# A change to a kernel

A Trainium2 kernel in Tile for eight cores. Each change is traced through the code before it is run; then its result is given, and at the end why.

## The inputs

From the reference program:

~~~python
D_MODEL = 1024
BATCH = 1
SEQ = 1024
DEPTH = 2
GRID_W = 64
CTX_LEN = 256
CONV_W = 256
FOUR_GROUPS = 4
FOUR_GROUP_DIM = 64
FOUR_W = FOUR_GROUPS * FOUR_GROUP_DIM
N_HEADS = 8
N_KV = 2
GROUP = N_HEADS // N_KV
HEAD_DIM = 64
ATT_W = N_HEADS * HEAD_DIM
KV_W = N_KV * HEAD_DIM
MIX_W = CONV_W + FOUR_W + ATT_W
Q_START = 3 * CONV_W + FOUR_W
K_START = Q_START + ATT_W
V_START = K_START + KV_W
PROJ_W = V_START + KV_W
AXIS_DIM = HEAD_DIM // 2
ROPE_THETA = 10000.0
Q_BLOCK = 128
D_FF = 4 * D_MODEL
N_MOD = 6
EPS = 1e-6
kernel_name = "hybrid_conv_fourier_gqa_dit_block"
_drawn_inputs = setup_float32
def setup_float32(seed: int = 0) -> dict:
    key = jax.random.key(0)
    ks = jax.random.split(key, 20)
    f32 = jnp.float32
    D = D_MODEL
    nrm = lambda k, shp, s: jax.random.normal(k, shp, f32) * s
    return {
        "x": nrm(ks[0], (BATCH, SEQ, D), 1.0),
        "c": nrm(ks[1], (BATCH, D), 1.0),
        "ctx": nrm(ks[2], (BATCH, CTX_LEN, D), 1.0),
        "c_ctx": nrm(ks[3], (D,), 1.0),
        "w_ada": nrm(ks[4], (DEPTH, D, N_MOD * D), D ** -0.5),
        "b_ada": nrm(ks[5], (DEPTH, N_MOD * D), 0.01),
        "w_in": nrm(ks[6], (DEPTH, D, PROJ_W), D ** -0.5),
        "conv_w": nrm(ks[7], (DEPTH, 3, CONV_W), 3 ** -0.5),
        "q_gain": 1.0 + nrm(ks[8], (DEPTH, HEAD_DIM), 0.02),
        "k_gain": 1.0 + nrm(ks[9], (DEPTH, HEAD_DIM), 0.02),
        "w_out": nrm(ks[10], (DEPTH, MIX_W, D), MIX_W ** -0.5),
        "g_pre_mix": 1.0 + nrm(ks[11], (DEPTH, D), 0.02),
        "g_post_mix": 1.0 + nrm(ks[12], (DEPTH, D), 0.02),
        "g_pre_ffn": 1.0 + nrm(ks[13], (DEPTH, D), 0.02),
        "g_post_ffn": 1.0 + nrm(ks[14], (DEPTH, D), 0.02),
        "w_ffn_up": nrm(ks[15], (DEPTH, D, D_FF), D ** -0.5),
        "w_ffn_down": nrm(ks[16], (DEPTH, D_FF, D), D_FF ** -0.5),
    }
def setup_float32(seed=0):
    import zlib
    import numpy as np
    out = dict(_drawn_inputs(seed))
    spreads = {}
    factors = {'ctx': 5.126,
     'b_ada': 2.731,
     'q_gain': 8.0,
     'k_gain': 8.0,
     'g_pre_mix': 2.96,
     'g_post_mix': 4.04,
     'g_pre_ffn': 4.285,
     'g_post_ffn': 4.328}
    for name, (base, spread) in spreads.items():
        noise = np.random.default_rng([zlib.crc32(name.encode()), seed]).standard_normal(out[name].shape)
        drawn = base * np.exp(spread * noise) if base else spread * noise
        out[name] = __import__('jax').numpy.asarray(drawn.astype(out[name].dtype))
    for name, factor in factors.items():
        out[name] = (out[name] * factor).astype(out[name].dtype)
    return out
def setup_inputs():
    return {k: jnp.asarray(v).astype(jnp.bfloat16) for k, v in setup_float32(0).items()}
~~~

## The kernel

This version passes the check below. Parts that the changes do not touch are left out, as marked.

~~~python
import numpy as np
import ml_dtypes
import concourse.bass as bass
from concourse import mybir
BF = mybir.dt.bfloat16
F32 = mybir.dt.float32
AF = mybir.ActivationFunctionType
ALU = mybir.AluOpType
AX = mybir.AxisListType
NC = 8
D = 1024
NL = 128
NX = 32
T = NL + NX
KT = D // 128
CORES = ("core_a", "core_b", "hbm")
GROUPS = [list(range(NC))]
EPS = 1e-6
def input_shard_spec():
    return {
        "x": (None, CORES, None),
        "ctx": (None, CORES, None),
        "c": (None, CORES),
        "c_ctx": (CORES,),
        "w_ada": (None, CORES, None),
    }
def _tables():
    ident = np.eye(128)
    ones = np.full((128, 128), 1.0 / D)
    blk = np.kron(np.eye(2), np.full((64, 64), 1.0 / 64))
    r64 = np.zeros((64, 64))
    for a in range(2):
        for i in range(16):
            r64[a * 32 + 16 + i, a * 32 + i] = -1.0
            r64[a * 32 + i, a * 32 + 16 + i] = 1.0
    rot = np.kron(np.eye(2), r64)
    n = np.arange(64)
    ang = 2 * np.pi * ((n[:, None] * n[None, :]) % 64) / 64
    c64 = np.kron(np.eye(2), np.cos(ang) / 8)
    s64 = np.kron(np.eye(2), -np.sin(ang) / 8)
    const = np.concatenate([ident, ones, blk, rot, c64, s64], axis=1)
    rope = np.zeros((NC, 128, 2 * T + 16))
    inv = 1.0 / (10000.0 ** (np.arange(0, 32, 2) / 32.0))
    for r in range(NC):
        tok = r * NL + np.arange(NL)
        pos = np.stack([tok // 64, tok % 64], 0)
        ang = np.repeat(pos[:, None, :] * inv[None, :, None], 2, axis=0)
        ang = np.stack([pos[0][None] * inv[:, None]] * 2 + [pos[1][None] * inv[:, None]] * 2, 0)
        ang = ang.reshape(64, NL)
        ang = np.concatenate([ang, ang], 0)
        rope[r, :, 0:NL] = np.cos(ang)
        rope[r, :, NL:T] = 1.0
        rope[r, :, T:T + NL] = np.sin(ang)
        if r > 0:
            rope[r, :, 2 * T + r - 1] = 1.0
        if r < NC - 1:
            rope[r, :, 2 * T + 8 + r + 1] = 1.0
    dft = np.zeros((NC, 128, 8 * 256 + 128))
    for r in range(NC):
        l = np.arange(1024)
        s = r * NL + np.arange(NL)
        ang = 2 * np.pi * ((l[:, None] * s[None, :]) % 1024) / 1024
        tab = np.concatenate([np.cos(ang), np.sin(ang)], 1) / 32
        dft[r, :, 0:2048] = tab.reshape(8, 128, 256).transpose(1, 0, 2).reshape(128, 2048)
        l = np.arange(256)
        s = r * NX + np.arange(NX)
        ang = 2 * np.pi * ((l[:, None] * s[None, :]) % 256) / 256
        tab = np.concatenate([np.cos(ang), np.sin(ang)], 1) / 16
        dft[r, :, 2048:] = tab.reshape(2, 128, 64).transpose(1, 0, 2).reshape(128, 128)
    bf = ml_dtypes.bfloat16
    return const.astype(bf), rope.astype(np.float32), dft.astype(bf)
def kernel(tc, ins, outs):
# ... lines 73 to 75 left out
    const_d = nc.inline_tensor(const_np, name="k_const")
    rope_d = nc.inline_tensor(rope_np, name="k_rope")
    dft_d = nc.inline_tensor(dft_np, name="k_dft")
    pid = nc.scalar.partition_id()
    PE, V, S, G = nc.tensor, nc.vector, nc.scalar, nc.gpsimd
    with (
        tc.sbuf_pool(name="cst", bufs=1) as cst,
        tc.sbuf_pool(name="wp", bufs=12) as wp,
        tc.sbuf_pool(name="act", bufs=1) as act,
        tc.psum_pool(name="psA", bufs=3) as psA,
        tc.psum_pool(name="psB", bufs=2) as psB,
    ):
        def A(dt=F32):
            return psA.tile([128, 1024], dt, name="A", tag="A")
        def B(dt=F32):
            return psB.tile([128, 512], dt, name="B", tag="B")
        S.preload_act_table_set("natural_log_exp_and_others")
        p1 = cst.tile([96, 128], BF, name="p1")
        p2 = cst.tile([82, 128], BF, name="p2")
        xt = cst.tile([128, 1024], BF, name="xt")
        ct = cst.tile([NX, 1024], BF, name="ct")
        const = cst.tile([128, 768], BF, name="const")
        rope = cst.tile([128, 2 * T + 16], F32, name="rope")
        dft = cst.tile([128, 8 * 256 + 128], BF, name="dft")
        S.dma_start(out=p2[80:81, :], in_=ins["c"][:, :])
        S.dma_start(out=p2[81:82, :], in_=ins["c_ctx"][:].unsqueeze(0))
        nc.sync.dma_start(out=const[:], in_=const_d[:, :])
        for i, n in enumerate(["g_pre_mix", "g_post_mix", "g_pre_ffn", "g_post_ffn"]):
            S.dma_start(out=p2[16 * i:16 * i + 16, :], in_=ins[n][:, :].rearrange("l (k p) -> (l k) p", p=128))
        S.dma_start(out=p2[64:76, :], in_=ins["conv_w"][:, :, :].rearrange("l t (k p) -> (l t k) p", p=128))
        for i, n in enumerate(["q_gain", "k_gain"]):
            for h in range(2):
                S.dma_start(out=p2[76 + 2 * i:78 + 2 * i, 64 * h:64 * h + 64], in_=ins[n][:, :])
        wad = []
        def load_ada(l, c0, n):
            t = wp.tile([128, 4096], BF, name="w", tag="w")
            nc.sync.dma_start(out=t[:, 0:n], in_=ins["w_ada"][l, :, c0:c0 + n])
            wad.append((l, c0, n, t))
        def w_ada(l, j):
            for ll, c0, n, t in wad:
                if ll == l and c0 <= 128 * j < c0 + n:
                    return t[:, 128 * j - c0:128 * j - c0 + 128]
        load_ada(0, 0, 2048)
        nc.sync.dma_start(out=xt[:], in_=ins["x"][0])
        nc.sync.dma_start(out=ct[:], in_=ins["ctx"][0])
        nc.sync.dma_start(out=p1[:], in_=ins["b_ada"][:, :].rearrange("l (k p) -> (l k) p", p=128))
        S.dma_start(out=rope[:], in_=rope_d[bass.ds(pid, 1)].rearrange("a p f -> (a p) f"))
        S.dma_start(out=dft[:], in_=dft_d[bass.ds(pid, 1)].rearrange("a p f -> (a p) f"))
        ident = const[:, 0:128]
        ones = const[:, 128:256]
        blk = const[:, 256:384]
        rotm = const[:, 384:512]
        c64 = const[:, 512:640]
        s64 = const[:, 640:768]
        cosT = rope[:, 0:T]
# ... lines 131 to 133 left out
        eps = cst.tile([128, 1], F32, name="eps")
        V.memset(eps[:], EPS)
        wq = {}
        loads = []
        def wchunk(key, aps):
            t = wp.tile([128, 4096], BF, name="w", tag="w")
            for dst, src in aps(t):
                loads.append(nc.sync.dma_start(out=dst, in_=src))
            wq[key] = t
        def load_in(l):
            for c in range(4):
                wchunk(("in", l, c), lambda t, c=c: [(
                    t[:, 0:3584].rearrange("p (k f) -> p k f", k=2),
                    ins["w_in"][l, 256 * c:256 * c + 256, :].rearrange("(k p) f -> p k f", p=128))])
        def load_out(l):
            wchunk(("out", l, 0), lambda t: [(
                t[:].rearrange("p (k f) -> p k f", k=4),
                ins["w_out"][l, 0:512, :].rearrange("(k p) f -> p k f", p=128))])
            wchunk(("out", l, 1), lambda t: [(
                t[64 * g:64 * g + 64, :].rearrange("p (k f) -> p k f", k=4),
                ins["w_out"][l, 512 + 256 * g:768 + 256 * g, :].rearrange("(k p) f -> p k f", p=64)) for g in range(2)])
        def load_up(l):
            for k in range(8):
                wchunk(("up", l, k), lambda t, k=k: [(t[:], ins["w_ffn_up"][l, 128 * k:128 * k + 128, :])])
        def load_down(l):
            for c in range(8):
                wchunk(("down", l, c), lambda t, c=c: [(
                    t[:].rearrange("p (k f) -> p k f", k=4),
                    ins["w_ffn_down"][l, 512 * c:512 * c + 512, :].rearrange("(k p) f -> p k f", p=128))])
        def w_in(l, k, c0, n):
            return wq[("in", l, k // 2)][:, (k % 2) * 1792 + c0:(k % 2) * 1792 + c0 + n]
        def w_out(l, k, m):
            return wq[("out", l, k // 4)][:, (k % 4) * 1024 + m * 128:(k % 4) * 1024 + m * 128 + 128]
        def w_up(l, k, m):
            return wq[("up", l, k)][:, m * 128:m * 128 + 128]
        def w_down(l, k, c0, n):
            return wq[("down", l, k // 4)][:, (k % 4) * 1024 + c0:(k % 4) * 1024 + c0 + n]
        load_in(0)
        load_ada(0, 2048, 4096)
        load_out(0)
        parT = cst.tile([128, 82], F32, name="parT")
        badaT = cst.tile([128, 96], F32, name="badaT")
        b = B(BF)
        PE.transpose(b[:, 0:82], p2[:], ident[0:82, 0:82])
        V.tensor_copy(parT[:], b[:, 0:82])
        b = B(BF)
        PE.transpose(b[:, 0:96], p1[:], ident[0:96, 0:96])
        S.copy(badaT[:], b[:, 0:96])
        sg = cst.tile([128, 2], F32, name="sg")
        sc = cst.tile([128, 2], BF, name="sc")
        S.activation(sg[:], parT[:, 80:82], AF.Exp, scale=-1.0)
        V.tensor_scalar(out=sg[:], in0=sg[:], scalar1=1.0, scalar2=None, op0=ALU.add)
        V.reciprocal(sg[:], sg[:])
        V.tensor_tensor(out=sc[:], in0=sg[:], in1=parT[:, 80:82], op=ALU.mult)
        adaA = cst.tile([128, 32], F32, name="adaA")
        adaB = cst.tile([128, 160], F32, name="adaB")
        gA = cst.tile([128, NC, 32], F32, name="gA")
        gB = cst.tile([128, NC, 160], F32, name="gB")
        mod = [cst.tile([128, 48, 2], F32, name=f"mod{l}") for l in range(2)]
        def ada_mm(ps, l, j0, j1, off):
            for j in range(j0, j1):
                PE.matmul(ps[:, off + 2 * (j - j0):off + 2 * (j - j0) + 2], w_ada(l, j),
                          sc[:], start=True, stop=True)
        b = B()
        ada_mm(b, 0, 0, 16, 0)
        V.tensor_copy(adaA[:], b[:, 0:32])
        def gather(cc, sem, pairs):
            inc = 0
            for dst, src, pat in pairs:
                inc += cc.remote_dma_broadcast_einops(dst, src, remote_sem=sem, repeat=pat)
            return inc
        with tc.collective(replica_groups=GROUPS, shared_outs=[gA[:]], sems=1) as cc:
            inc = gather(cc, cc.sems[0], [(gA[:], adaA[:], "R p f -> S p R f")])
            cc.wait_inc(cc.sems[0], inc, acquire=[gA[:]])
        def ada_fold(dst, src, bias):
            V.tensor_reduce(dst, src, AX.X, ALU.add)
            V.tensor_tensor(out=dst, in0=dst, in1=bias, op=ALU.add)
        ada_fold(mod[0][:, 0:16, :], gA[:].rearrange("p r (j c) -> p j c r", c=2),
                 badaT[:, 0:16].unsqueeze(2).to_broadcast([128, 16, 2]))
        def par(row):
            return parT[:, row:row + 8].unsqueeze(2).to_broadcast([128, 8, 2])
        coef = {}
        def make_scale(l, name, j, row):
            t = cst.tile([128, 8, 2], F32, name=f"{name}{l}")
            V.scalar_tensor_tensor(out=t[:], in0=mod[l][:, 8 * j:8 * j + 8, :], scalar=1.0, in1=par(row + 8 * l),
                                   op0=ALU.add, op1=ALU.mult)
            coef[(name, l)] = t
        def make_gate(l, name, j, row):
            t = cst.tile([128, 8, 2], F32, name=f"{name}{l}")
            V.tensor_tensor(out=t[:], in0=mod[l][:, 8 * j:8 * j + 8, :], in1=par(row + 8 * l), op=ALU.mult)
            coef[(name, l)] = t
        make_scale(0, "A1", 1, 0)
        xres = act.tile([128, KT, T], F32, name="xres")
        sq = act.tile([128, KT, T], BF, name="sq")
        xr = act.tile([128, KT, T], BF, name="xr")
        h = act.tile([128, KT, T], BF, name="h")
        yg = act.tile([128, KT, T], BF, name="yg")
        lnt = act.tile([128, T], F32, name="lnt")
        rs = act.tile([128, 4, T], F32, name="rs")
        b = A(BF)
        for k in range(KT):
            PE.transpose(b[:, 128 * k:128 * k + 128], xt[:, 128 * k:128 * k + 128], ident)
        V.tensor_copy(xres[:, :, 0:NL], b[:, 0:1024].rearrange("p (k t) -> p k t", k=8))
        b = B(BF)
# ... lines 238 to 240 left out
        def square(n):
            S.activation(sq[:, :, 0:n], xres[:, :, 0:n], AF.Square)
        def rstd(n):
            p = B()
            for k in range(KT):
                PE.matmul(p[:, 0:n], ones, sq[:, k, 0:n], start=(k == 0), stop=(k == 7))
            S.activation(lnt[:, 0:n], p[:, 0:n], AF.Ln, bias=eps[:])
            r = B()
            S.activation(r[:, 0:n], lnt[:, 0:n], AF.Exp, scale=-0.5)
            return r
        def modulated(l, name, j, n):
            square(n)
            r = rstd(n)
            V.tensor_tensor(out=xr[:, :, 0:n], in0=xres[:, :, 0:n],
                            in1=r[:, 0:n].unsqueeze(1).to_broadcast([128, KT, n]), op=ALU.mult)
            a = coef[(name, l)]
            for k in range(KT):
                for i, (lo, hi) in enumerate([(0, NL), (NL, n)]):
                    if lo < hi:
                        V.tensor_scalar(out=h[:, k, lo:hi], in0=xr[:, k, lo:hi], scalar1=a[:, k, i:i + 1],
                                        scalar2=mod[l][:, 8 * j + k, i:i + 1], op0=ALU.mult, op1=ALU.add)
        def post_norm(l, name, n, gemm):
            g = coef[(name, l)]
            for half in range(2):
                p = A()
                pv = p[:].rearrange("p (m f) -> p m f", m=4)
                for mi in range(4):
                    gemm(pv[:, mi, 0:n], 4 * half + mi)
                S.activation(sq[:, 4 * half:4 * half + 4, 0:n], pv[:, :, 0:n], AF.Square)
                for mi in range(4):
                    m = 4 * half + mi
                    for i, (lo, hi) in enumerate([(0, NL), (NL, n)]):
                        if lo < hi:
                            V.tensor_scalar(out=yg[:, m, lo:hi], in0=pv[:, mi, lo:hi], scalar1=g[:, m, i:i + 1],
                                            scalar2=None, op0=ALU.mult)
            r = rstd(n)
            for half in range(2):
                p = A()
                pv = p[:].rearrange("p (m f) -> p m f", m=4)[:, :, 0:n]
                sl = slice(4 * half, 4 * half + 4)
                V.tensor_tensor(out=pv, in0=yg[:, sl, 0:n], in1=r[:, 0:n].unsqueeze(1).to_broadcast([128, 4, n]),
                                op=ALU.mult)
                V.tensor_tensor(out=xres[:, sl, 0:n], in0=xres[:, sl, 0:n], in1=pv, op=ALU.add)
        att_tiles = {}
        def alloc_layer(l):
            d = {}
            for g in range(2):
                d["kL", g] = act.tile([128, NC, NL], BF, name=f"kL{l}{g}")
                d["kC", g] = act.tile([128, NC, NX], BF, name=f"kC{l}{g}")
# ... lines 290 to 293 left out
            d["v"] = act.tile([128, NC, 130], BF, name=f"v{l}")
            d["vcT"] = act.tile([128, NC, NX], BF, name=f"vcT{l}")
            d["f"] = act.tile([128, NC, 256], BF, name=f"f{l}")
            d["z"] = act.tile([128, NC, 8], BF, name=f"z{l}")
            if l == 0:
                d["fcT"] = act.tile([128, 2, NC, NX], BF, name=f"fcT{l}")
            return d
        lay = [alloc_layer(0)] * 2
        qa = [act.tile([128, 4, NL], BF, name=f"qa{g}") for g in range(2)]
        qc = [act.tile([128, 4, NX], BF, name=f"qc{g}") for g in range(2)]
# ... lines 304 to 307 left out
        kT = act.tile([128, T], BF, name="kT")
        vf = act.tile([128, 130 + 256], BF, name="vf")
        G.memset(vf[:, 64:65], 1.0)
        G.memset(vf[:, 129:130], 1.0)
        cT = act.tile([128, 3, NX], BF, name="cT")
        zed = act.tile([128, 2, 4], BF, name="zed")
        vC = act.tile([128, 2, 130], BF, name="vC")
        G.memset(vC[:, :, 64:65], 1.0)
        G.memset(vC[:, :, 129:130], 1.0)
        catT = act.tile([128, 8, T], BF, name="catT")
        usb = act.tile([128, 2, T], F32, name="usb")
        zp = act.tile([128, 2, T + 4], F32, name="zp")
        G.memset(zp[:], 0.0)
        cv = act.tile([128, 2, T + 2], F32, name="cv")
        bgs = act.tile([128, 2, T], F32, name="bgs")
        qsq = act.tile([128, 4, T], BF, name="qsq")
        qg = act.tile([128, 4, T], BF, name="qg")
        qm = act.tile([128, 4, T], F32, name="qm")
        pT = [None, None]
        pC = act.tile([128, 4, 128], BF, name="pC")
        attL = act.tile([128, 4, 128], BF, name="attL")
        attC = act.tile([128, 128], BF, name="attC")
        uF = act.tile([128, 2, 256], BF, name="uF")
        wF = act.tile([128, 2, 2, 256], BF, name="wF")
        hz = act.tile([128, NC, 8], F32, name="hz")
        hs = act.tile([128, 8], F32, name="hs")
        rl = [act.tile([128, 4, T], BF, name=f"rl{i}") for i in range(2)]
        def head_norm_rope(pv, nh, n, gain_col, dsts):
            S.activation(qsq[:, 0:nh, 0:n], pv[:, :, 0:n], AF.Square)
            s = A() if nh > 1 else B()
# ... lines 338 to 346 left out
            for m in range(nh):
                PE.matmul(rv[:, m, :], rotm, qg[:, m, 0:n], start=True, stop=True)
            G.tensor_tensor(out=qm[:, 0:nh, 0:n], in0=qg[:, 0:nh, 0:n],
                            in1=cosT[:, 0:n].unsqueeze(1).to_broadcast([128, nh, n]), op=ALU.mult)
            V.tensor_tensor(out=rv, in0=rv, in1=sinT[:, 0:n].unsqueeze(1).to_broadcast([128, nh, n]), op=ALU.mult)
            for dst, p0, p1, c0, c1 in dsts:
                V.tensor_tensor(out=dst, in0=rv[p0:p1, :, c0:c1], in1=qm[p0:p1, 0:nh, c0:c1], op=ALU.add)
        def mixer(l):
            last = l == 1
            n = NL if last else T
            d = lay[l]
            modulated(l, "A1", 0, T)
            def proj(dst, c0, nn):
                for k in range(KT):
                    PE.matmul(dst, w_in(l, k, c0, 128), h[:, k, 0:nn], start=(k == 0), stop=(k == 7))
            p = B()
            pv = p[:].rearrange("p (m f) -> p m f", f=256)[:, 0:1, :]
            proj(pv[:, 0, 0:T], 1536, T)
            head_norm_rope(pv, 1, T, 78 + l, [(kT[:].unsqueeze(1), 0, 128, 0, T)])
            p = B()
# ... lines 367 to 387 left out
            if not last:
                V.tensor_tensor(out=zp[:, :, NL + 3:T + 3], in0=usb[:, :, NL:T], in1=pv[:, 2:4, NL:T], op=ALU.mult)
                V.tensor_copy(zed[:, :, 2:3], zp[:, :, NL + 3:NL + 4])
                V.tensor_copy(zed[:, :, 3:4], zp[:, :, T + 2:T + 3])
            else:
                V.memset(zed[:, :, 2:4], 0.0)
            shared = [d["kL", 0][:], d["kL", 1][:], d["kC", 0][:], d["kC", 1][:], d["v"][:], d["vcT"][:], d["f"][:], d["z"][:]]
            if not last:
                shared.append(d["fcT"][:])
            with tc.collective(replica_groups=GROUPS, shared_outs=shared, sems=3) as cc:
                ks, vs, fs = cc.sems
                pat = "R p f -> S p R f"
                jobs = []
                for g in range(2):
                    q0 = 64 * g
                    jobs.append((d["kL", g][q0:q0 + 64], kT[q0:q0 + 64, 0:NL], pat))
                    jobs.append((d["kC", g][q0:q0 + 64], kT[q0:q0 + 64, NL:T], pat))
                ik = gather(cc, ks, jobs)
# ... lines 406 to 410 left out
                fi = gather(cc, fs, jobs)
                cc.wait_inc(ks, ik, acquire=shared[0:4])
                cc.wait_inc(vs, iv, acquire=shared[4:6])
                cc.wait_inc(fs, fi, acquire=shared[6:])
            p = A()
            pv = p[:].rearrange("p (m f) -> p m f", m=4)
# ... lines 417 to 422 left out
            for g in range(2):
                dsts.append((qa[g][64 * g:64 * g + 64], 64 * g, 64 * g + 64, 0, NL))
                if not last:
                    dsts.append((qc[g][64 * g:64 * g + 64], 64 * g, 64 * g + 64, NL, T))
            head_norm_rope(pv, 4, n, 76 + l, dsts)
            p = B()
            for i in range(2):
                proj(p[:, 256 * i:256 * i + n], 256 + 128 * i, n)
            S.copy(bgs[:, :, 0:n], p[:].rearrange("p (i f) -> p i f", i=2)[:, :, 0:n])
            mxp = act.tile([128, 2, 4, 2], F32, name="mxp", tag="mxp", bufs=2)
            nm = act.tile([128, 8], BF, name="nm", tag="nm", bufs=2)
            mxc = act.tile([128, 2], F32, name="mxc", tag="mxc", bufs=2)
            nmc = act.tile([128, 2], BF, name="nmc", tag="nmc", bufs=2)
# ... lines 436 to 450 left out
            for g in range(2):
                pT[g] = act.tile([128, 10, 512], BF, name=f"pT{g}", tag=f"P{g}")
            def scores(g):
# ... lines 454 to 465 left out
                mm = act.tile([128, 4], F32, name="mm", tag="mm", bufs=2)
# ... lines 467 to 473 left out
            def probs(g):
                for c in range(5):
                    a = A()
                    for i in range(2):
                        kt = 2 * c + i
                        lhs = d["kL", g][:, kt, :] if kt < 8 else d["kC", g][:, 4 * (kt - 8):4 * (kt - 8) + 4].rearrange("p r t -> p (r t)")
                        PE.matmul(a[:, 512 * i:512 * i + 512], lhs, qa[g][:].rearrange("p j t -> p (j t)"), start=True, stop=True)
                    S.activation(pT[g][:, 2 * c:2 * c + 2, :], a[:].rearrange("p (i f) -> p i f", i=2), AF.Exp, scale=0.125)
            def weighted(g):
                b = B()
                for kt in range(10):
                    rhs = d["v"][:, kt, 65 * g:65 * g + 65] if kt < 8 else vC[:, kt - 8, 65 * g:65 * g + 65]
                    for j in range(4):
                        PE.matmul(b[:, 65 * j:65 * j + 65], pT[g][:, kt, 128 * j:128 * j + 128], rhs,
                                  start=(kt == 0 and j == 0), stop=(kt == 9), skip_group_check=True)
                rec = act.tile([128, 4, 1], F32, name="rec", tag="rec", bufs=2)
                bv = b[:, 0:260].rearrange("p (j f) -> p j f", f=65)
                V.reciprocal(rec[:], bv[:, :, 64:65])
                V.tensor_tensor(out=attL[:, :, 64 * g:64 * g + 64], in0=bv[:, :, 0:64],
                                in1=rec[:].to_broadcast([128, 4, 64]), op=ALU.mult)
# ... lines 494 to 537 left out
            hz2 = act.tile([128, NC, 8], F32, name="hz2", tag="hz2")
            hs2 = act.tile([128, 8], F32, name="hs2", tag="hs2")
# ... lines 540 to 547 left out
                def tap(t):
                    col = 64 + 6 * l + 2 * t + i
                    return parT[:, col:col + 1]
# ... lines 551 to 557 left out
            if not last:
# ... lines 559 to 570 left out
                rec = act.tile([128, 2, 1], F32, name="recc", tag="recc")
# ... lines 572 to 580 left out
            for j in range(4):
                PE.transpose(b[:, 128 * j:128 * j + 128], attL[:, j, :], ident)
            V.tensor_copy(catT[:, 4:8, 0:NL], b[:, 0:512].rearrange("p (j t) -> p j t", j=4))
            def gemm(dst, m):
                for k in range(8):
                    PE.matmul(dst, w_out(l, k, m), catT[:, k, 0:n], start=(k == 0), stop=(k == 7))
            post_norm(l, "G1", n, gemm)
        def ffn_up(l, n):
            modulated(l, "A2", 3, n)
            aT = act.tile([128, 32, T], BF, name="aT", tag="P0")
            for c in range(8):
                p = A()
                pv = p[:].rearrange("p (m f) -> p m f", m=4)
                for mi in range(4):
                    for k in range(KT):
                        PE.matmul(pv[:, mi, 0:n], w_up(l, k, 4 * c + mi), h[:, k, 0:n], start=(k == 0), stop=(k == 7))
                r = rl[c % 2]
                S.activation(r[:, :, 0:n], pv[:, :, 0:n], AF.Relu)
                V.tensor_tensor(out=aT[:, 4 * c:4 * c + 4, 0:n], in0=r[:, :, 0:n], in1=r[:, :, 0:n], op=ALU.mult)
            return aT
        mixer_args = None
        load_ada(1, 0, 4096)
        load_ada(1, 4096, 2048)
        load_up(0)
        load_down(0)
        mixer_head = mixer
        def rest_of_ada():
            b = B()
            ada_mm(b, 0, 16, 48, 0)
            ada_mm(b, 1, 0, 48, 64)
            V.tensor_copy(adaB[:], b[:, 0:160])
            with tc.collective(replica_groups=GROUPS, shared_outs=[gB[:]], sems=1) as cc:
                inc = gather(cc, cc.sems[0], [(gB[:], adaB[:], "R p f -> S p R f")])
                cc.wait_inc(cc.sems[0], inc, acquire=[gB[:]])
            gv = gB[:].rearrange("p r (j c) -> p j c r", c=2)
            ada_fold(mod[0][:, 16:48, :], gv[:, 0:32], badaT[:, 16:48].unsqueeze(2).to_broadcast([128, 32, 2]))
            ada_fold(mod[1][:], gv[:, 32:80], badaT[:, 48:96].unsqueeze(2).to_broadcast([128, 48, 2]))
            make_gate(0, "G1", 2, 16)
            make_scale(0, "A2", 4, 32)
            make_gate(0, "G2", 5, 48)
            make_scale(1, "A1", 1, 0)
            make_gate(1, "G1", 2, 16)
            make_scale(1, "A2", 4, 32)
            make_gate(1, "G2", 5, 48)
        rest_of_ada()
        mixer(0)
        aT = ffn_up(0, T)
        def gemm_down0(dst, m):
            for k in range(32):
                PE.matmul(dst, w_down(0, k, 128 * m, 128), aT[:, k, :], start=(k == 0), stop=(k == 31))
        load_in(1)
        load_out(1)
        load_up(1)
        load_down(1)
        post_norm(0, "G2", T, gemm_down0)
        mixer(1)
        identf = cst.tile([128, 128], F32, name="identf")
        onesf = cst.tile([128, 128], F32, name="onesf")
        V.tensor_copy(identf[:], ident)
        G.memset(onesf[:], 1.0)
        xg = act.tile([128, 2, 1024], F32, name="xg", tag="P1")
        xtok = xg[:, 0, :]
        gbc = xg[:, 1, :]
        diag = act.tile([128, 8, 128], F32, name="diag")
        a = A()
        for k in range(KT):
            PE.transpose(a[:, 128 * k:128 * k + 128], xres[:, k, 0:NL], identf[:])
        V.tensor_copy(xtok, a[:])
        for k in range(KT):
            V.tensor_scalar(out=diag[:, k, :], in0=identf[:], scalar1=coef[("G2", 1)][:, k, 0:1], scalar2=None, op0=ALU.mult)
        a = A()
        for i in range(2):
            PE.matmul(a[:, 512 * i:512 * i + 512], onesf[:], diag[:, 4 * i:4 * i + 4, :].rearrange("p k f -> p (k f)"),
                      start=True, stop=True)
        S.copy(gbc, a[:])
        aT = ffn_up(1, NL)
        a = A()
        for i in range(2):
            for k in range(32):
                PE.matmul(a[:, 512 * i:512 * i + 512], aT[:, k, 0:NL], w_down(1, k, 512 * i, 512), start=(k == 0), stop=(k == 31))
        junk = act.tile([128, 1024], BF, name="junk", tag="xrt")
        ss = act.tile([128, 2], F32, name="ss")
        for i in range(2):
            S.activation(junk[:, 512 * i:512 * i + 512], a[:, 512 * i:512 * i + 512], AF.Square, scale=1.0 / 32,
                         accum_out=ss[:, i:i + 1])
        sv = act.tile([128, 1], F32, name="sv")
        V.tensor_tensor(out=sv[:], in0=ss[:, 0:1], in1=ss[:, 1:2], op=ALU.add)
        S.activation(sv[:], sv[:], AF.Ln, bias=eps[:])
        S.activation(sv[:], sv[:], AF.Exp, scale=-0.5)
        fin = act.tile([128, 1024], BF, name="fin")
        allf = [wp.tile([128, 4096], BF, name="w", tag="w") for i in range(2)]
        av = [t[:].rearrange("p (r f) -> p r f", r=NC) for t in allf]
        ov = out[0].rearrange("(r p) f -> p r f", p=128)
        with tc.collective(replica_groups=GROUPS, shared_outs=[t[:] for t in allf], sems=2) as cc:
            for i in range(2):
                sl = slice(512 * i, 512 * i + 512)
                V.scalar_tensor_tensor(out=a[:, sl], in0=a[:, sl], scalar=sv[:], in1=gbc[:, sl], op0=ALU.mult, op1=ALU.mult)
                V.tensor_tensor(out=fin[:, sl], in0=a[:, sl], in1=xtok[:, sl], op=ALU.add)
                inc = gather(cc, cc.sems[i], [(av[i], fin[:, sl], "R p f -> S p R f")])
                cc.wait_inc(cc.sems[i], inc, acquire=[allf[i][:]])
        for i in range(2):
            sl = slice(512 * i, 512 * i + 512)
            nc.sync.dma_start(out=ov[:, :, sl], in_=av[i])
~~~

## The check

Each version is built for the chip and then run in the instruction-level simulator with its race detector on. The run must end, and the outputs must be finite and agree with the reference within bounds. A version can fail by a data race, a semaphore race, a deadlock, NaN or inf, wrong values, a read of memory that it has not written, or a refusal by the build. The simulator fills memory that was never written with NaN and refuses most reads of bytes that still belong to an earlier tile. Tile gives a tile its slot at its first write; tiles of one tag take their slots in the order in which the code first writes them, while other ready work may be reordered; a deadlock over slots is found when the kernel is built. The race detector takes semaphore waits and drains, with what follows from them, as order. Queue order serves between TensorE's matmuls and transposes, except in the row-tile case below; on another engine it does not order a compute instruction's write after an earlier compute instruction's read, whatever the distance. It also counts as data races, when nothing orders them, two engines on one PSUM bank and 32-partition quadrant, reads included; two matmuls from different row tiles of one tiling mode into one bank and quadrant; and two Pool instructions in which different Q7 cores both read or both write the same 16 partitions, the cores being counted from each operand's start partition. A wait on an engine's compute instruction covers its earlier compute instructions. Most reads of SBUF or PSUM bytes last written under another tensor's name are refused, padding included.

## Change 1, to the kernel above

~~~diff
--- before.py
+++ after.py
@@ -2,6 +2,8 @@
 import ml_dtypes
 import concourse.bass as bass
 from concourse import mybir
+from concourse.kernels.custom_comms.operand import get_peer_info
+from concourse.libnrt import ArmIdentity
 BF = mybir.dt.bfloat16
 F32 = mybir.dt.float32
 AF = mybir.ActivationFunctionType
@@ -16,6 +18,7 @@
 CORES = ("core_a", "core_b", "hbm")
 GROUPS = [list(range(NC))]
 EPS = 1e-6
+SYNC = mybir.DependencyInfo(mybir.DependencyClass.Sync, mybir.DependencyReason.DATA)
 def input_shard_spec():
     return {
         "x": (None, CORES, None),
@@ -23,6 +26,8 @@
         "c": (None, CORES),
         "c_ctx": (CORES,),
         "w_ada": (None, CORES, None),
+        "w_ffn_up": (None, None, "hbm"),
+        "w_ffn_down": (None, "hbm", None),
     }
 def _tables():
     ident = np.eye(128)
@@ -91,25 +96,30 @@
             return psB.tile([128, 512], dt, name="B", tag="B")
         S.preload_act_table_set("natural_log_exp_and_others")
         p1 = cst.tile([96, 128], BF, name="p1")
-        p2 = cst.tile([82, 128], BF, name="p2")
+        p2 = cst.tile([80, 128], BF, name="p2")
         xt = cst.tile([128, 1024], BF, name="xt")
         ct = cst.tile([NX, 1024], BF, name="ct")
         const = cst.tile([128, 768], BF, name="const")
         rope = cst.tile([128, 2 * T + 16], F32, name="rope")
         dft = cst.tile([128, 8 * 256 + 128], BF, name="dft")
-        S.dma_start(out=p2[80:81, :], in_=ins["c"][:, :])
-        S.dma_start(out=p2[81:82, :], in_=ins["c_ctx"][:].unsqueeze(0))
-        nc.sync.dma_start(out=const[:], in_=const_d[:, :])
-        for i, n in enumerate(["g_pre_mix", "g_post_mix", "g_pre_ffn", "g_post_ffn"]):
-            S.dma_start(out=p2[16 * i:16 * i + 16, :], in_=ins[n][:, :].rearrange("l (k p) -> (l k) p", p=128))
-        S.dma_start(out=p2[64:76, :], in_=ins["conv_w"][:, :, :].rearrange("l t (k p) -> (l t k) p", p=128))
-        for i, n in enumerate(["q_gain", "k_gain"]):
-            for h in range(2):
-                S.dma_start(out=p2[76 + 2 * i:78 + 2 * i, 64 * h:64 * h + 64], in_=ins[n][:, :])
+        sg = cst.tile([128, 2], F32, name="sg")
+        sc = cst.tile([128, 2], BF, name="sc")
+        cin = cst.tile([128, 2], BF, name="cin")
+        nc.sync.dma_start(out=cin[:, 0:1], in_=ins["c"][0, :].unsqueeze(1))
+        nc.sync.dma_start(out=cin[:, 1:2], in_=ins["c_ctx"][:].unsqueeze(1))
+        S.dma_start(out=const[:], in_=const_d[:, :])
         wad = []
+        loads = []
+        def load(dst, src):
+            i = nc.sync.dma_start(out=dst, in_=src)
+            if len(loads) >= 3:
+                tc.add_manual_dep(i.ins, loads[-3].ins.name, SYNC, reason="at most three weight loads in flight")
+            loads.append(i)
+            return i
         def load_ada(l, c0, n):
             t = wp.tile([128, 4096], BF, name="w", tag="w")
-            nc.sync.dma_start(out=t[:, 0:n], in_=ins["w_ada"][l, :, c0:c0 + n])
+            for o in range(0, n, 2048):
+                load(t[:, o:o + 2048], ins["w_ada"][l, :, c0 + o:c0 + o + 2048])
             wad.append((l, c0, n, t))
         def w_ada(l, j):
             for ll, c0, n, t in wad:
@@ -117,8 +127,18 @@
                     return t[:, 128 * j - c0:128 * j - c0 + 128]
         load_ada(0, 0, 2048)
         nc.sync.dma_start(out=xt[:], in_=ins["x"][0])
-        nc.sync.dma_start(out=ct[:], in_=ins["ctx"][0])
+        S.dma_start(out=ct[:], in_=ins["ctx"][0])
         nc.sync.dma_start(out=p1[:], in_=ins["b_ada"][:, :].rearrange("l (k p) -> (l k) p", p=128))
+        S.activation(sg[:], cin[:], AF.Exp, scale=-1.0)
+        V.tensor_scalar(out=sg[:], in0=sg[:], scalar1=1.0, scalar2=None, op0=ALU.add)
+        V.reciprocal(sg[:], sg[:])
+        V.tensor_tensor(out=sc[:], in0=sg[:], in1=cin[:], op=ALU.mult)
+        for i, n in enumerate(["q_gain", "k_gain"]):
+            for h in range(2):
+                S.dma_start(out=p2[76 + 2 * i:78 + 2 * i, 64 * h:64 * h + 64], in_=ins[n][:, :])
+        for i, n in enumerate(["g_pre_mix", "g_post_mix", "g_pre_ffn", "g_post_ffn"]):
+            S.dma_start(out=p2[16 * i:16 * i + 16, :], in_=ins[n][:, :].rearrange("l (k p) -> (l k) p", p=128))
+        S.dma_start(out=p2[64:76, :], in_=ins["conv_w"][:, :, :].rearrange("l t (k p) -> (l t k) p", p=128))
         S.dma_start(out=rope[:], in_=rope_d[bass.ds(pid, 1)].rearrange("a p f -> (a p) f"))
         S.dma_start(out=dft[:], in_=dft_d[bass.ds(pid, 1)].rearrange("a p f -> (a p) f"))
         ident = const[:, 0:128]
@@ -134,57 +154,66 @@
         eps = cst.tile([128, 1], F32, name="eps")
         V.memset(eps[:], EPS)
         wq = {}
-        loads = []
-        def wchunk(key, aps):
+        def wchunk(key, parts):
             t = wp.tile([128, 4096], BF, name="w", tag="w")
-            for dst, src in aps(t):
-                loads.append(nc.sync.dma_start(out=dst, in_=src))
             wq[key] = t
+            return [load(dst, src) for dst, src in parts(t)]
+        IN_COLS = [(1536, 0, 0), (1664, 0, 128), (768, 0, 256), (896, 0, 384), (0, 1, 0), (128, 1, 128), (512, 1, 256),
+                   (640, 1, 384), (1024, 2, 0), (1152, 2, 128), (1280, 2, 256), (1408, 2, 384), (256, 3, 0), (384, 3, 128)]
+        IN_PARTS = [(0, 1536, 0, 256), (0, 768, 256, 256), (1, 0, 0, 256), (1, 512, 256, 256),
+                    (2, 1024, 0, 256), (2, 1280, 256, 256), (3, 256, 0, 256)]
         def load_in(l):
             for c in range(4):
                 wchunk(("in", l, c), lambda t, c=c: [(
-                    t[:, 0:3584].rearrange("p (k f) -> p k f", k=2),
-                    ins["w_in"][l, 256 * c:256 * c + 256, :].rearrange("(k p) f -> p k f", p=128))])
+                    t[:].rearrange("p (k f) -> p k f", k=8)[:, :, o:o + n],
+                    ins["w_in"][l, :, c0:c0 + n].rearrange("(k p) f -> p k f", p=128))
+                    for cc, c0, o, n in IN_PARTS if cc == c])
         def load_out(l):
             wchunk(("out", l, 0), lambda t: [(
-                t[:].rearrange("p (k f) -> p k f", k=4),
-                ins["w_out"][l, 0:512, :].rearrange("(k p) f -> p k f", p=128))])
+                t[:, 2048 * i:2048 * i + 2048].rearrange("p (k f) -> p k f", k=2),
+                ins["w_out"][l, 256 * i:256 * i + 256, :].rearrange("(k p) f -> p k f", p=128)) for i in range(2)])
             wchunk(("out", l, 1), lambda t: [(
                 t[64 * g:64 * g + 64, :].rearrange("p (k f) -> p k f", k=4),
                 ins["w_out"][l, 512 + 256 * g:768 + 256 * g, :].rearrange("(k p) f -> p k f", p=64)) for g in range(2)])
         def load_up(l):
-            for k in range(8):
-                wchunk(("up", l, k), lambda t, k=k: [(t[:], ins["w_ffn_up"][l, 128 * k:128 * k + 128, :])])
+            for c in range(4):
+                wchunk(("up", l, c), lambda t, c=c: [(
+                    t[:, 2048 * i:2048 * i + 2048].rearrange("p (k f) -> p k f", k=4),
+                    ins["w_ffn_up"][l, 512 * i:512 * i + 512, 512 * c:512 * c + 512].rearrange("(k p) f -> p k f", p=128))
+                    for i in range(2)])
         def load_down(l):
-            for c in range(8):
+            for c in range(4):
                 wchunk(("down", l, c), lambda t, c=c: [(
-                    t[:].rearrange("p (k f) -> p k f", k=4),
-                    ins["w_ffn_down"][l, 512 * c:512 * c + 512, :].rearrange("(k p) f -> p k f", p=128))])
+                    t[:, 2048 * i:2048 * i + 2048].rearrange("p (k f) -> p k f", k=2),
+                    ins["w_ffn_down"][l, 512 * c + 256 * i:512 * c + 256 * i + 256, :].rearrange("(k p) f -> p k f", p=128))
+                    for i in range(2)])
         def w_in(l, k, c0, n):
-            return wq[("in", l, k // 2)][:, (k % 2) * 1792 + c0:(k % 2) * 1792 + c0 + n]
+            for b0, c, o in IN_COLS:
+                if b0 <= c0 < b0 + 128:
+                    f = 512 * k + o + c0 - b0
+                    return wq[("in", l, c)][:, f:f + n]
         def w_out(l, k, m):
             return wq[("out", l, k // 4)][:, (k % 4) * 1024 + m * 128:(k % 4) * 1024 + m * 128 + 128]
         def w_up(l, k, m):
-            return wq[("up", l, k)][:, m * 128:m * 128 + 128]
+            f = 512 * k + 128 * (m % 4)
+            return wq[("up", l, m // 4)][:, f:f + 128]
         def w_down(l, k, c0, n):
             return wq[("down", l, k // 4)][:, (k % 4) * 1024 + c0:(k % 4) * 1024 + c0 + n]
         load_in(0)
         load_ada(0, 2048, 4096)
+        load_ada(1, 0, 4096)
+        load_ada(1, 4096, 2048)
         load_out(0)
-        parT = cst.tile([128, 82], F32, name="parT")
+        load_up(0)
+        load_down(0)
+        parT = cst.tile([128, 80], F32, name="parT")
         badaT = cst.tile([128, 96], F32, name="badaT")
         b = B(BF)
-        PE.transpose(b[:, 0:82], p2[:], ident[0:82, 0:82])
-        V.tensor_copy(parT[:], b[:, 0:82])
+        PE.transpose(b[:, 0:80], p2[:], ident[0:80, 0:80])
+        V.tensor_copy(parT[:], b[:, 0:80])
         b = B(BF)
         PE.transpose(b[:, 0:96], p1[:], ident[0:96, 0:96])
         S.copy(badaT[:], b[:, 0:96])
-        sg = cst.tile([128, 2], F32, name="sg")
-        sc = cst.tile([128, 2], BF, name="sc")
-        S.activation(sg[:], parT[:, 80:82], AF.Exp, scale=-1.0)
-        V.tensor_scalar(out=sg[:], in0=sg[:], scalar1=1.0, scalar2=None, op0=ALU.add)
-        V.reciprocal(sg[:], sg[:])
-        V.tensor_tensor(out=sc[:], in0=sg[:], in1=parT[:, 80:82], op=ALU.mult)
         adaA = cst.tile([128, 32], F32, name="adaA")
         adaB = cst.tile([128, 160], F32, name="adaB")
         gA = cst.tile([128, NC, 32], F32, name="gA")
@@ -248,7 +277,7 @@
             r = B()
             S.activation(r[:, 0:n], lnt[:, 0:n], AF.Exp, scale=-0.5)
             return r
-        def modulated(l, name, j, n):
+        def modulated(l, name, j, n, h):
             square(n)
             r = rstd(n)
             V.tensor_tensor(out=xr[:, :, 0:n], in0=xres[:, :, 0:n],
@@ -351,11 +380,11 @@
             V.tensor_tensor(out=rv, in0=rv, in1=sinT[:, 0:n].unsqueeze(1).to_broadcast([128, nh, n]), op=ALU.mult)
             for dst, p0, p1, c0, c1 in dsts:
                 V.tensor_tensor(out=dst, in0=rv[p0:p1, :, c0:c1], in1=qm[p0:p1, 0:nh, c0:c1], op=ALU.add)
-        def mixer(l):
+        def mixer(l, extra=None):
             last = l == 1
             n = NL if last else T
             d = lay[l]
-            modulated(l, "A1", 0, T)
+            modulated(l, "A1", 0, T, h)
             def proj(dst, c0, nn):
                 for k in range(KT):
                     PE.matmul(dst, w_in(l, k, c0, 128), h[:, k, 0:nn], start=(k == 0), stop=(k == 7))
@@ -429,6 +458,8 @@
             for i in range(2):
                 proj(p[:, 256 * i:256 * i + n], 256 + 128 * i, n)
             S.copy(bgs[:, :, 0:n], p[:].rearrange("p (i f) -> p i f", i=2)[:, :, 0:n])
+            if extra:
+                extra()
             mxp = act.tile([128, 2, 4, 2], F32, name="mxp", tag="mxp", bufs=2)
             nm = act.tile([128, 8], BF, name="nm", tag="nm", bufs=2)
             mxc = act.tile([128, 2], F32, name="mxc", tag="mxc", bufs=2)
@@ -585,25 +616,40 @@
                 for k in range(8):
                     PE.matmul(dst, w_out(l, k, m), catT[:, k, 0:n], start=(k == 0), stop=(k == 7))
             post_norm(l, "G1", n, gemm)
-        def ffn_up(l, n):
-            modulated(l, "A2", 3, n)
-            aT = act.tile([128, 32, T], BF, name="aT", tag="P0")
-            for c in range(8):
-                p = A()
-                pv = p[:].rearrange("p (m f) -> p m f", m=4)
-                for mi in range(4):
-                    for k in range(KT):
-                        PE.matmul(pv[:, mi, 0:n], w_up(l, k, 4 * c + mi), h[:, k, 0:n], start=(k == 0), stop=(k == 7))
-                r = rl[c % 2]
-                S.activation(r[:, :, 0:n], pv[:, :, 0:n], AF.Relu)
-                V.tensor_tensor(out=aT[:, 4 * c:4 * c + 4, 0:n], in0=r[:, :, 0:n], in1=r[:, :, 0:n], op=ALU.mult)
-            return aT
-        mixer_args = None
-        load_ada(1, 0, 4096)
-        load_ada(1, 4096, 2048)
-        load_up(0)
-        load_down(0)
-        mixer_head = mixer
+        pas = {}
+        for arm in (ArmIdentity(i, n=128) for i in range(128)):
+            pas[arm.logical] = arm.pa
+        def to_partner(cc, sem, dst, src):
+            for arm in tc.SwitchCoreId([mybir.EngineType.Pool], n=128):
+                base = arm.logical - arm.logical % 8
+                info = get_peer_info(arm.pa, pas[base + ((arm.logical % 8) ^ 1)])
+                cc.remote_dma(dst, src, remote_sem=sem, pid=info.peer_pid, routing_id=info.peer_routing_id,
+                              dma_engine_mask=info.peer_dma_mask)
+            return bin(info.peer_dma_mask).count("1")
+        h2f = act.tile([128, 2, KT * T], BF, name="h2f")
+        part = act.tile([128, 2, KT * T], BF, name="part")
+        def ffn(l, n, down):
+            hv = [h2f[:, i, 0:KT * n].rearrange("p (k t) -> p k t", k=KT) for i in range(2)]
+            modulated(l, "A2", 3, n, hv[0])
+            aT = act.tile([128, 2, 16, T], BF, name="aT", tag="P0")
+            with tc.collective(replica_groups=GROUPS, shared_outs=[h2f[:, 1, :], part[:, 1, :]], sems=2) as cc:
+                inc = to_partner(cc, cc.sems[0], h2f[:, 1, 0:KT * n], h2f[:, 0, 0:KT * n])
+                cc.wait_inc(cc.sems[0], inc, acquire=[h2f[:, 1, :]])
+                for who in range(2):
+                    for c in range(4):
+                        p = A()
+                        pv = p[:].rearrange("p (m f) -> p m f", m=4)
+                        for mi in range(4):
+                            for k in range(KT):
+                                PE.matmul(pv[:, mi, 0:n], w_up(l, k, 4 * c + mi), hv[who][:, k, :],
+                                          start=(k == 0), stop=(k == 7))
+                        r = rl[c % 2]
+                        S.activation(r[:, :, 0:n], pv[:, :, 0:n], AF.Relu)
+                        V.tensor_tensor(out=aT[:, who, 4 * c:4 * c + 4, 0:n], in0=r[:, :, 0:n], in1=r[:, :, 0:n], op=ALU.mult)
+                down(1, aT)
+                inc = to_partner(cc, cc.sems[1], part[:, 1, 0:KT * n], part[:, 0, 0:KT * n])
+                cc.wait_inc(cc.sems[1], inc, acquire=[part[:, 1, :]])
+            return down(0, aT)
         def rest_of_ada():
             b = B()
             ada_mm(b, 0, 16, 48, 0)
@@ -622,17 +668,26 @@
             make_gate(1, "G1", 2, 16)
             make_scale(1, "A2", 4, 32)
             make_gate(1, "G2", 5, 48)
-        rest_of_ada()
-        mixer(0)
-        aT = ffn_up(0, T)
-        def gemm_down0(dst, m):
-            for k in range(32):
-                PE.matmul(dst, w_down(0, k, 128 * m, 128), aT[:, k, :], start=(k == 0), stop=(k == 31))
+        mixer(0, rest_of_ada)
         load_in(1)
         load_out(1)
         load_up(1)
         load_down(1)
-        post_norm(0, "G2", T, gemm_down0)
+        def down0(who, aT):
+            def gemm(dst, m):
+                for k in range(16):
+                    PE.matmul(dst, w_down(0, k, 128 * m, 128), aT[:, who, k, :], start=(k == 0), stop=(k == 15 and who == 1))
+                if who == 0:
+                    PE.matmul(dst, ident, part[:, 1, T * m:T * m + T], start=False, stop=True)
+            if who == 0:
+                return post_norm(0, "G2", T, gemm)
+            for half in range(2):
+                p = A()
+                pv = p[:].rearrange("p (m f) -> p m f", m=4)
+                for mi in range(4):
+                    gemm(pv[:, mi, 0:T], 4 * half + mi)
+                S.copy(part[:, 0, 4 * half * T:4 * half * T + 4 * T].rearrange("p (m t) -> p m t", m=4), pv[:, :, 0:T])
+        ffn(0, T, down0)
         mixer(1)
         identf = cst.tile([128, 128], F32, name="identf")
         onesf = cst.tile([128, 128], F32, name="onesf")
@@ -653,11 +708,18 @@
             PE.matmul(a[:, 512 * i:512 * i + 512], onesf[:], diag[:, 4 * i:4 * i + 4, :].rearrange("p k f -> p (k f)"),
                       start=True, stop=True)
         S.copy(gbc, a[:])
-        aT = ffn_up(1, NL)
-        a = A()
-        for i in range(2):
-            for k in range(32):
-                PE.matmul(a[:, 512 * i:512 * i + 512], aT[:, k, 0:NL], w_down(1, k, 512 * i, 512), start=(k == 0), stop=(k == 31))
+        def down1(who, aT):
+            a = A()
+            for i in range(2):
+                for k in range(16):
+                    PE.matmul(a[:, 512 * i:512 * i + 512], aT[:, who, k, 0:NL], w_down(1, k, 512 * i, 512),
+                              start=(k == 0), stop=(k == 15 and who == 1))
+                if who == 0:
+                    PE.matmul(a[:, 512 * i:512 * i + 512], ident, part[:, 1, 512 * i:512 * i + 512], start=False, stop=True)
+                else:
+                    S.copy(part[:, 0, 512 * i:512 * i + 512], a[:, 512 * i:512 * i + 512])
+            return a
+        a = ffn(1, NL, down1)
         junk = act.tile([128, 1024], BF, name="junk", tag="xrt")
         ss = act.tile([128, 2], F32, name="ss")
         for i in range(2):
~~~

### Trace

**1. The diff in order.**
- Imports, and `SYNC`, a dependency descriptor.
- Shard spec: `w_ffn_up` split by columns and `w_ffn_down` by rows over "hbm".
- `p2` has 80 rows; `c` and `c_ctx` go to a new `cin` [128,2]; `const` moves to the scalar queue.
- `load` chains each weight DMA to the third one before it.
- The `sg`/`sc` computation moves up and reads `cin`.
- `load_in` is regrouped by columns with `IN_COLS`/`IN_PARTS`; up and down use four `wp` tiles each.
- Ada, up and down loads of layer 0 are issued earlier.
- `modulated` takes its output; `mixer` gets `extra`, which runs `rest_of_ada`.
- `ffn` sends activations to a partner core, with new tiles `h2f` and `part`, two semaphores per call, and `aT` still under tag "P0".
- `down0`/`down1` add the partner's partial sum through an identity matmul.

**2. `p2`, `cin`, `sc`.** Are all 80 rows written? The gains write 0:16, 16:32, 32:48 and 48:64, `conv_w` writes 64:76, and the q and k gains write 76:78 and 78:80 in two 64-column halves. All 80 rows are covered. The largest tap column is 64+6+4+1 = 75, and the head gain column is at most 79. Both `cin` columns are written by the two sync DMAs before `S.activation(sg[:], cin[:], ...)`. Closed.

**3. `w_in` mapping.** `f = 512 * k + o + c0 - b0`. First block: 1536 is at o=0 of tile 0, filled by (0,1536,0,256). Middle block: 512 is at o=256 of tile 1, filled by (1,512,256,256). Last block: 384 is at o=128 of tile 3, filled by (3,256,0,256). The 14 blocks of 128 columns make 1792. Tile 3 leaves columns 256:512 of each k unwritten, but no `IN_COLS` entry points there. Callers in left-out lines cannot be checked; a 256-wide read at 768 would also be contiguous in tile 0.

**4. Up and down.** With the hbm axis of 2, each core holds 2048 columns or rows. `load_up` c=0..3 reads columns 0..2047, and i=0 and 1 fill k=0..3 and k=4..7 at 512 columns each. `w_up(l,7,15)` reads tile 3 at 3584+384 = 3968, ending at 4096. `w_down(l,15,...)` reads tile 3 at 3072 onward. Both lie in written bytes.

**5. Can the twelve `wp` slots deadlock?** First-write order is ada0a (1), in0 (2-5), ada0b (6), ada1a (7), ada1b (8), out0 (9,10), up0 (11-14), down0 (15-18). The 13th waits for ada0a, which the first `ada_mm` frees. Tiles 14-17 wait for in0, read in `mixer(0)`, and tile 18 for ada0b, read in `rest_of_ada`. All that those readers need was loaded earlier. in1 (19-22) waits for ada1 and out0; out1 and up1 wait for up0 and down0, read in `ffn(0)`; down1 (29-32) waits for down0 and in1. Each wait is on a reader whose weights precede it. With three loads present, `loads[-3]` is the load three earlier, so the manual edge points backward in program order. No cycle appears.

**6. `rest_of_ada` inside `mixer`.** Are its results used too early? `mixer(0)` begins with "A1" and `mod[0][:, 0:16]`, folded beforehand. "G1" is first read in `post_norm` at the mixer's end, after `extra()`. Closed.

**7. Partner sums.** For who=1, `start=(k == 0)` and `stop=(k == 15 and who == 1)`; the result goes to `part[:, 0]`. The partner receives it in `part[:, 1]`. For who=0, 16 matmuls are followed by `PE.matmul(dst, ident, part[:, 1, ...], start=False, stop=True)`. The first clears the written bits and the rest accumulate; each group ends before the next in its bank begins, so the bank-wide clear that the Trainium skill's PSUM page states does no harm. The identity is symmetric, so the partial is added unturned. In layer 1, KT·n = 1024 elements match the two 512-wide copies.

**8. Exchange order.** `h2f[:, 1, :]` is read after `cc.wait_inc(cc.sems[0], ...)`, and `part[:, 1]` after the wait on `sems[1]`. Both are declared in `shared_outs`, as earlier receive tiles are. `inc` comes from the last arm's mask; whether all arms have the same count is not on the printed lines. It stays an open risk, not a finding.

**9. PSUM and operands.** psA has 3 × 2 banks and psB 2 × 1, so 8 banks as before. `S.copy` reads PSUM and writes bf16 to SBUF, which is legal.

**10. Does SBUF still hold everything?** `h2f` is 2·8·160·2 = 5120 bytes per partition and `part` another 5120, both under fresh names in `act` with `bufs=1`. `h` remains for the mixer, so nothing is given back. Bytes per partition, rounded up to 32:
- `cst`: p1 256, p2 256, xt 2048, ct 2048, const 1536, rope 1344, dft 4352, eps 32, parT 320, badaT 384, sg, sc and cin 96, adaA 128, adaB 640, gA 1024, gB 5120, mod 768, eight coefficients 512, identf and onesf 1024. Total 21,888.
- `wp`: 12 × 8192 = 98,304.
- `act`, first part: xres 5120, sq, xr, h and yg 10,240, lnt 640, rs 2560, kL 4096, kC 1024, v 2080, vcT 512, f 4096, z 128, fcT 1024. Total 31,520.
- `act`, second part: qa 2048, qc 512, kT 320, vf 800, cT 192, zed 32, vC 544, catT 2560, usb 1280, zp 1312, cv 1312, bgs 1280, qsq and qg 2560, qm 2560. Running 48,832.
- `act`, third part: pC 1024, attL 1024, attC 256, uF 1024, wF 2048, hz 256, hs 32, rl 2560, small tagged tiles 768. Running 57,824.
- `act`, last part: P0 10,240, P1 10,240, diag 4096, "xrt" 2048, ss and sv 64, fin 2048. Running 86,560.

**11. The comparison.** 21,888 + 98,304 + 86,560 = 206,752. The Trainium skill's SBUF page gives 224 KiB active, about 208 KiB usable after the 16 KiB descriptor scratch, that is 212,992 bytes. Before the new pair, 6,240 bytes remain. With 10,240 added the total is 216,992, over by 4,000.

**12. Could the sum be too high?** Dropping all rounding saves only a few hundred bytes. If `rs`, `hz` and `hs`, whose uses are not printed, took no space, 2,848 bytes would come off, still leaving an excess. `aT` is 2·16·160·2 = 10,240, equal to `pT`, so "P0" neither grows nor shrinks. Left-out tiles can only add. The page's "about" is the remaining doubt.

**13. Forecast.** The arithmetic, slots, semaphores and partial sums close on the printed lines; the mask count stays open. The space excess comes at build time, before any instruction runs, and holds on every schedule. The forecast is that the build refuses the kernel for lack of SBUF space.

Verdict before the run: the build refuses it (chance of passing: 27 in 100).

### Result

The version was refused by the build.

~~~text
ValueError: Not enough space for pool "act" with 94.53125 kb per partition, max_allocated=0 in MemoryType.SB. There was 90.46875 kb per partition left
Pool allocated at kernel.py:100
~~~

## Trying a fix

Steps 10 to 12 found this fault. Their 86,560 plus 10,240 bytes for `h2f` and `part` is 96,800, the message's 94.53125 kb for pool "act"; 90.46875 kb is 92,640 bytes, so 4,160 must go. `diag` and `fin` can use tag "P0" while it is idle.

~~~diff
--- before.py
+++ after.py
@@ -697,5 +697,5 @@
         xtok = xg[:, 0, :]
         gbc = xg[:, 1, :]
-        diag = act.tile([128, 8, 128], F32, name="diag")
+        diag = act.tile([128, 8, 128], F32, name="diag", tag="P0")
         a = A()
         for k in range(KT):
@@ -730,5 +730,5 @@
         S.activation(sv[:], sv[:], AF.Ln, bias=eps[:])
         S.activation(sv[:], sv[:], AF.Exp, scale=-0.5)
-        fin = act.tile([128, 1024], BF, name="fin")
+        fin = act.tile([128, 1024], BF, name="fin", tag="P0")
         allf = [wp.tile([128, 4096], BF, name="w", tag="w") for i in range(2)]
         av = [t[:].rearrange("p (r f) -> p r f", r=NC) for t in allf]
~~~

The patch removes 4,096 and 2,048 bytes, leaving 90,656 against 92,640. Tag "P0" then passes from `pT[0]` of `mixer(1)` to `diag`, `aT` and `fin`; each earlier tile's last reader precedes the next first write, so no slot cycle appears. The new risk is small. What the refusal hid weighs more: the partner exchange has never run, and its count taken from `peer_dma_mask` may not match. Chance of passing: 66 in 100.

The patched version failed with a semaphore race.

~~~text
concourse.bass_interp.WorkerRaceCondition: Worker process crashed during simulation: 1 (exit code 1), 2 (exit code 1), 3 (exit code 1), 4 (exit code 1), 5 (exit code 1), 6 (exit code 1)
Worker 1 raised bass_rust.SemaphoreRace: core 6 (I-2112) increments semaphore 255:monotonic_255 from 64 to 66 and is ordered neither after Pool (I-1153)'s wait for it >= 64 nor after core 0 (I-1146) (incremented it to 50), core 1 (I-1146) (incremented it to 52), core 6 (I-1146) (incremented it to 54), core 5 (I-1146) (incremented it to 56), core 2 (I-1146) (incremented it to 58), core 7 (I-1146) (incremented it to 60), core 4 (I-1146) (incremented it to 62), core 3 (I-1146) (incremented it to 64), which that wait counted: on hardware it may land first and be what that wait saw instead.
(The other workers' errors are in this exception's `raised`, and on stderr.)
~~~

### A second try, on top of the first

The first fault is gone; it hid another. The steps of 2 from eight cores, 48 to 64, match a fourth 16-count ready signal, likely that of the `ffn(0)` collective after `gA`, `mixer(0)` and `gB`; 64 to 66 would then be core 6's signal for `mixer(1)`. In `ffn`, `to_partner` sends only to core `^ 1`. So nothing tells core 6 that a core outside its pair has passed its Pool wait for 64, nor that all signals have landed there. Change 1's two-core exchange replaced no such message with one. A repair needs an all-to-all message sent after both partner sends, and a next ready signal that waits for it, as long as the successive collectives share this one counter. The final collective follows `ffn(1)` in the same way, so both later collectives receive the held buffers.

~~~diff
--- before.py
+++ after.py
@@ -424,5 +424,5 @@
             if not last:
                 shared.append(d["fcT"][:])
-            with tc.collective(replica_groups=GROUPS, shared_outs=shared, sems=3) as cc:
+            with tc.collective(replica_groups=GROUPS, shared_outs=shared + (held if last else []), sems=3) as cc:
                 ks, vs, fs = cc.sems
                 pat = "R p f -> S p R f"
@@ -629,9 +629,11 @@
         h2f = act.tile([128, 2, KT * T], BF, name="h2f")
         part = act.tile([128, 2, KT * T], BF, name="part")
+        tok = act.tile([128, NC, 8], BF, name="tok")
+        held = [h2f[:, 1, :], part[:, 1, :], tok[:]]
         def ffn(l, n, down):
             hv = [h2f[:, i, 0:KT * n].rearrange("p (k t) -> p k t", k=KT) for i in range(2)]
             modulated(l, "A2", 3, n, hv[0])
             aT = act.tile([128, 2, 16, T], BF, name="aT", tag="P0")
-            with tc.collective(replica_groups=GROUPS, shared_outs=[h2f[:, 1, :], part[:, 1, :]], sems=2) as cc:
+            with tc.collective(replica_groups=GROUPS, shared_outs=held, sems=3) as cc:
                 inc = to_partner(cc, cc.sems[0], h2f[:, 1, 0:KT * n], h2f[:, 0, 0:KT * n])
                 cc.wait_inc(cc.sems[0], inc, acquire=[h2f[:, 1, :]])
@@ -650,4 +652,7 @@
                 inc = to_partner(cc, cc.sems[1], part[:, 1, 0:KT * n], part[:, 0, 0:KT * n])
                 cc.wait_inc(cc.sems[1], inc, acquire=[part[:, 1, :]])
+                V.memset(part[:, 0, 0:8], 0.0)
+                inc = gather(cc, cc.sems[2], [(tok[:], part[:, 0, 0:8], "R p f -> S p R f")])
+                cc.wait_inc(cc.sems[2], inc, acquire=[tok[:]])
             return down(0, aT)
         def rest_of_ada():
@@ -734,5 +739,5 @@
         av = [t[:].rearrange("p (r f) -> p r f", r=NC) for t in allf]
         ov = out[0].rearrange("(r p) f -> p r f", p=128)
-        with tc.collective(replica_groups=GROUPS, shared_outs=[t[:] for t in allf], sems=2) as cc:
+        with tc.collective(replica_groups=GROUPS, shared_outs=[t[:] for t in allf] + held, sems=2) as cc:
             for i in range(2):
                 sl = slice(512 * i, 512 * i + 512)
~~~

The memset of `part[:, 0, 0:8]` waits for the partner send that reads it, so `tok` leaves each core after its sends. The next ready signal, with `held` among its buffers, should wait for all eight tokens and for the last reads of the received halves. `tok` adds 128 bytes to 90,656. Risks are a ready signal that ignores an acquired buffer, and an unseen race between `mixer(1)` and `ffn(1)`. Chance of passing: 54 in 100.

The patched version passed the check.

The run confirms that the added order removes the reported race; it was not run on a chip. The patch cures both faults but adds more order than the reported race needs. "A repair needs an all-to-all message sent after both partner sends" is too strict: for that race the message need only leave each core after its Pool wait for 64. Whether `h2f` and `part` have to stand in `held` beside `tok` was not tested. The old `ffn_up` had no collective, and the one that `ffn` opens brought the fault. That the count of 64 belongs to `ffn(0)` rests on no left-out line opening a collective, which was guessed.

## Why change 1 failed

A pool must fit in what the pools opened before it leave. That rule is the message's; the roughly 208 KiB of usable space is the figure of the Trainium skill's SBUF page. Before the change, about 6,080 bytes of slack protected "act".

The second fault falls under the settled rule on counts: an increment that a wait did not count must be ordered after that wait, or after the increments that it counted. A counter that successive collectives share therefore needs messages that carry each core's progress to every later signaller. Every collective printed before the change sends from each core to all eight, with `"R p f -> S p R f"`, and the check reported no race there. `ffn` opens a collective over all eight but sends data only within pairs. The token restores the all-to-all message, and its receive tile among the next collective's shared buffers makes the ready signal wait for it.

On a chip. The build refuses this version, so no program exists and nothing reaches a chip.

The trace in hindsight. The forecast was right, and steps 10 and 11 decided it. The itemised 86,560 for "act" before the new pair is exact. Step 11 is false in "over by 4,000": the shortfall is 4,160. Its "6,240 bytes remain" is false by the same 160: the message leaves 6,080. If the limit is exactly 212,992 bytes, "cst" and "wp" take 120,352, not 120,192, so 160 bytes went uncounted; the message does not say where. Step 1 is false in that the ada loads issued earlier are those of layer 1, not of layer 0; nothing turned on it. Step 12's doubt about "about" is settled by the result, and the exact match shows that the left-out tiles of "act" took no further space.

Step 13 is false in that the semaphores close on the printed lines: once the pools fitted, the check found a semaphore race. Step 8 looked only at the data exchanged, not at the ready signals between collectives. Its question on the mask count could not be tested in the refused version; the patched version still returns `bin(info.peer_dma_mask).count("1")` and passed the check with it.

To carry over. When a change adds tiles under new names or tags to a pool, add up every pool's bytes per partition against the usable SBUF and check whether an idle tag or an existing tile could serve instead. When it adds a collective in which some core sends nothing to some other core, also ask what orders each core's next ready signal after the other cores' waits, or after the increments that those waits counted.
